# A change to a kernel

A Trainium2 kernel in raw Bass. Each change is traced through the code before it is run; then its result is given, and at the end why.

## The inputs

From the reference program:

~~~python
D_MODEL = 1024
BATCH = 1
SEQ = 256
DEPTH = 2
FOX_HEADS = 8
FOX_HEAD_DIM = 64
FOX_WIDTH = FOX_HEADS * FOX_HEAD_DIM
MLA_HEADS = 8
MLA_NOPE_DIM = 64
MLA_ROPE_DIM = 32
MLA_V_DIM = 64
MLA_WIDTH = MLA_HEADS * MLA_V_DIM
D_MIX = FOX_WIDTH + MLA_WIDTH
Q_LORA_RANK = 256
KV_LORA_RANK = 128
ROPE_THETA = 10000.0
IN_WIDTH = 3 * FOX_WIDTH + FOX_HEADS + Q_LORA_RANK + KV_LORA_RANK + MLA_ROPE_DIM
Q_BLOCK = 128
N_GROUPS = 8
EXPERTS_PER_GROUP = 4
N_EXPERTS = N_GROUPS * EXPERTS_PER_GROUP
TOP_K_IN_GROUP = 2
D_EXPERT = 256
EXPERT_BLOCK = 128
NORM_EPS = 1e-6
MIX_WIDTH = D_MODEL // 2
RET_HEAD_DIM = 128
RET_HEADS = MIX_WIDTH // RET_HEAD_DIM
RET_CHUNK = 128
ROPE_BASE = 10000.0
RWKV_HEAD_DIM = 64
RWKV_HEADS = MIX_WIDTH // RWKV_HEAD_DIM
DECAY_LORA = 64
AAA_LORA = 64
GATE_LORA = 128
CONV_WIDTH = 3
N_BRANCHES = 3
RET_COLS = 4 * MIX_WIDTH
RWKV_COLS = 3 * MIX_WIDTH + DECAY_LORA + AAA_LORA + GATE_LORA
CONV_COLS = 3 * MIX_WIDTH
N_GROUPS_2 = 4
TOP_K = 2
def setup_inputs(seed=0):
    out = dict(first_inputs(seed))
    for name, value in second_inputs(seed + 1).items():
        if name != "x":
            out[name + "_2"] = value
    return out
def setup_inputs(seed=0):
    import zlib
    import numpy as np
    out = dict(_drawn_inputs(seed))
    spreads = {}
    factors = {'q_norm': 2.889,
     'norm1_g_2': 3.206,
     'norm2_g_2': 3.994,
     'final_norm_g_2': 8.601,
     'b_ada_2': 2.672,
     'b_gate_2': 8.0,
     'ret_gn_g_2': 8.0,
     'rwkv_k_k_2': 17.804,
     'rwkv_gn_g_2': 29.979,
     'b_router_group_2': 22.755,
     'b_router_expert_2': 7.081}
    for name, (base, spread) in spreads.items():
        noise = np.random.default_rng([zlib.crc32(name.encode()), seed]).standard_normal(out[name].shape)
        drawn = base * np.exp(spread * noise) if base else spread * noise
        out[name] = __import__('jax').numpy.asarray(drawn.astype(out[name].dtype))
    for name, factor in factors.items():
        out[name] = (out[name] * factor).astype(out[name].dtype)
    return out
~~~

## The kernel

This version passes the check below. Parts that the changes do not touch are left out, as marked.

~~~python
from contextlib import ExitStack
import numpy as np
import concourse.bass as bass
from concourse import mybir
F32 = mybir.dt.float32
I32 = mybir.dt.int32
ALU = mybir.AluOpType
ACT = mybir.ActivationFunctionType
AX = mybir.AxisListType.X
P = 128
L = 2
T = 256
TT = T // P
# ... lines 14 to 21 left out
NE = 32
# ... lines 23 to 85 left out
R1_N, R2_N = NG1 + NE, NG2 + NE
# ... lines 87 to 92 left out
def build(nc, dram, out):
    ctx = ExitStack()
    with ctx:
# ... lines 96 to 119 left out
        arena = sb("arena", [P, 22016])
# ... lines 121 to 698 left out
        def head_rms_out(l, ada, extra_in):
# ... lines 700 to 705 left out
            nr1 = NG1 + NE
# ... lines 707 to 1624 left out
        QUAD = 4
        NQ = NE // QUAD
        ROUNDS = T // WIN
        ITEMS = NQ + 2 * T // WIN
        xtok = ar(0, TT, D)
        Xw = xnT[:, 0:4, :].rearrange("p a (b s) -> p (a b) s", s=P)
        Yw = xnT[:, 4:8, :].rearrange("p a t -> p (a t)")
# ... lines 1632 to 1634 left out
        gwT = ar(4096, T)
        rank_tab = ar(4352, ROUNDS * NE * TT)
        gate_tab = ar(4864, (NQ + 1) * QUAD * TT)
        extra = [ar(5632 + SLOT * i, SLOT) for i in range(4)]
        RANK_AT, GATE_AT, LOADS_AT, QUAD_AT, LAST_AT = (i * (ITEMS + 1) for i in range(5))
        def moe(tag, feed, n0, f, extra_in, early, ng, gain, shift, gate_col, after):
            epg = NE // ng
            nr = ng + NE
            ft = f // P
            shared = f < MW
            per_turn = 3 * QUAD * f // MW
            n_gu = QUAD if shared else 2 * QUAD
# ... lines 1647 to 1650 left out
            onehot_ready, low_gathered, high_gathered, low_taken, high_taken, silu_ready, hid_made, hid_turned, hidT_ready, gw_ready, gw_turned, gwT_ready, y1_done, y1_taken, y0_taken, sum_ready = (
                sem(f"{tag}_{n}") for n in ("onehot", "xlow", "xhigh", "xlowtaken", "xhightaken", "silu", "hid", "hidturned", "hidT", "gw", "gwturned", "gwT", "y1", "y1taken", "y0taken", "sum"))
# ... lines 1653 to 1667 left out
            z, zs, ez, sel = (ar(at + 200 + 64 * i, TT, NE) for i in range(4))
            v8 = ar(at + 520, TT, 8)
            d21 = ar(at + 540, TT, 1)
            count = ar(at + 560, NE)
            most, rounds, cum = (ar(at + 600 + 8 * i, NQ) for i in range(3))
            more = ar(at + 640, NQ, ROUNDS - 1)
            past = ar(at + 720, ITEMS + 1, NQ)
# ... lines 1675 to 1681 left out
            def items(eng):
                return eng.value_load(meta[0:1, 0:1], min_val=NQ, max_val=ITEMS)
# ... lines 1684 to 1687 left out
            with nc.Block() as block:
                @block.sync
                def _(sp):
# ... lines 1691 to 1702 left out
                    if per_turn == RING:
                        for q in range(1, NQ):
# ... lines 1705 to 1708 left out
                        past_end = sp.value_load(offs[0:1, LAST_AT + NQ - 1:LAST_AT + NQ], min_val=0, max_val=ITEMS * per_turn) + per_turn
                    else:
                        n_items = items(sp)
                        q = sp.value_load(offs[0:1, QUAD_AT + 1:QUAD_AT + 2], min_val=0, max_val=NQ - 1)
                        for n in range(per_turn):
                            sp.wait_ge(w_used(), per_turn + (n0 + n - RING + 1) - (held if n < RING else 0))
                            fetch(q, n)
                        with sp.Fori(2, n_items) as it:
                            q = sp.value_load(offs[0:1, bass.ds(QUAD_AT + it, 1)], min_val=0, max_val=NQ - 1)
                            for n in range(per_turn):
                                sp.wait_ge(w_used(), it * per_turn + (n0 + n - RING + 1))
                                fetch(q, n)
                        past_end = n_items * per_turn
                    if after:
                        ahead = first_chunks(*after)
                        for n in range(RING):
                            sp.wait_ge(w_used(), past_end + (n0 + n - RING + 1))
                            load_early(sp, n, place(r0 + n), *ahead[n])
                @block.tensor
                def _(pe):
                    def turn_tokens(t):
                        for i in range(2):
                            for k in range(4):
                                last = nc.tensor.transpose(bank[(6, 7, 0, 1)[2 * t + i]][:, P * k:P * k + P], hT[:, 4 * i + k, P * t:P * t + P], K("ident"))
                            last.then_inc(tok_turned, 1)
                    turn_tokens(0)
                    turn_tokens(1)
                    pe.wait_ge(sel_ready, 1)
                    tri = K("tri")
                    o = bank[5]
                    nc.tensor.matmul(o[:, 0:NE], tri[:, 0:P], sel[:, 0, :], start=True, stop=True)
                    nc.tensor.matmul(o[:, NE:2 * NE], K("ones"), sel[:, 0, :], start=True, stop=False)
                    nc.tensor.matmul(o[:, NE:2 * NE], tri[:, T + P:2 * T], sel[:, 1, :], start=False, stop=True)
                    for t in range(TT):
                        last = nc.tensor.matmul(o[:, 2 * NE:3 * NE], K("ones"), sel[:, t, :], start=t == 0, stop=t == TT - 1)
                    last.then_inc(rank_ready, 1)
                    def gather():
                        for d in range(KT):
                            for t in range(TT):
                                last = nc.tensor.matmul(gather_banks[d // 4][:, P * (d % 4):P * (d % 4) + P], xtok[:, t, P * d:P * d + P], onehot[:, t, :],
                                                        start=t == 0, stop=t == TT - 1)
                            if d == 3:
                                last.then_inc(low_gathered, 1)
                        last.then_inc(high_gathered, 1)
                    def combine(ready=None, ds=range(KT)):
                        for d in ds:
                            last = nc.tensor.matmul(bank[d // 2][:, T * (d % 2):T * (d % 2) + T], Yw[:, P * d:P * d + P], gwT, start=False, stop=ready is not None, skip_group_check=True)
                            if ready is not None and d % 2:
                                last.then_inc(ready, 1)
                    pe.wait_ge(tok_taken, 4)
                    for b in range(4):
                        nc.tensor.matmul(bank[b][:, 0:1], K("ones"), K("zeros"), start=True, stop=False, skip_group_check=True)
                    pe.wait_ge(onehot_ready, 1)
                    gather()
                    def item(it, more, first_item=False):
                        if first_item:
                            loads = 0
                        elif per_turn == RING:
                            loads = pe.value_load(offs[0:1, bass.ds(LOADS_AT + it, 1)], min_val=0, max_val=16 * NQ)
                        else:
                            loads = it * (16 * per_turn // RING)
                        def here(n):
                            if first_item and n >= kept:
                                pe.wait_ge(extra_in, 16 * extras)
                                return extra[spots[n - kept]]
                            if first_item and held:
                                pe.wait_ge(w_loaded((n0 + n) % RING), 16 * ((n0 + n) // RING + 1))
                                return ring[:, place(n0 + n), :]
                            pe.wait_ge(w_loaded(slot(n)), loads + 16 * ((r0 + n) // RING + 1))
                            return ring[:, place(r0 + n), :]
                        pe.wait_ge(low_taken, it + 1)
                        pe.wait_ge(y1_taken, it + 1)
                        for o, first in ((gate_bank, 0),) if shared else ((gate_bank, 0), (up_bank, QUAD)):
                            if first:
                                pe.wait_ge(y0_taken, it + 1)
                            for k in range(KT):
                                if k == 4 and first == 0:
                                    pe.wait_ge(high_taken, it + 1)
                                n = first + k // 2
                                if k % 2 == 0:
                                    w = here(n)
                                for e in range(QUAD):
                                    at = MW * (QUAD * (k % 2) + e)
                                    last = nc.tensor.matmul(o[rows(e), :], Xw[:, k, rows(e)], w[:, at:at + MW], start=k == 0, stop=k == KT - 1)
# ... lines 1793 to 1800 stand in the diff
                        pe.wait_ge(hid_made, it + 1)
                        for j in range(ft):
                            last = nc.tensor.transpose(gate_bank[:, P * j:P * j + P], hid[:, P * j:P * j + P], K("ident"))
                        last.then_inc(hid_turned, 1)
                        pe.wait_ge(gw_ready, it + 1)
                        for t in range(TT):
                            last = nc.tensor.transpose(y0_bank[:, P * t:P * t + P], gw[:, t, :], K("ident"))
                        last.then_inc(gw_turned, 1)
                        pe.wait_ge(hidT_ready, it + 1)
                        pe.wait_ge(gwT_ready, it + 2)
                        for j in range(ft):
                            n = n_gu + j
                            w = here(n)
                            for half, o in ((1, y1_bank), (0, y0_bank)):
                                for e in range(QUAD):
                                    at = D * e + MW * half
                                    last = nc.tensor.matmul(o[rows(e), :], hidT[:, j, rows(e)], w[:, at:at + MW], start=j == 0, stop=j == ft - 1)
                                if half == 1 and j == ft - 1:
                                    last.then_inc(y1_done, 1)
                            last.then_inc(w_used(), 1)
                    item(0, True, True)
                    pe.wait_ge(tables_ready, 1)
                    n_items = items(pe)
                    with pe.Fori(1, n_items - 1) as it:
                        item(it, True)
                    item(n_items - 1, False)
                    pe.wait_ge(y1_taken, n_items + 1)
                    combine(sum_ready, range(4, 8))
                    pe.wait_ge(y0_taken, n_items + 1)
                    combine(sum_ready, range(4))
                    norm_sums(pe, norms, bank[4], PAIRS)
                @block.scalar
                def _(act):
                    def take_token(i):
                        act.wait_ge(tok_turned, i + 1)
                        nc.scalar.activation(xtok[:, i // 2, MW * (i % 2):MW * (i % 2) + MW], bank[(6, 7, 0, 1)[i]][:, :], ACT.Copy, scale=root_tok[:, i // 2:i // 2 + 1]).then_inc(tok_taken, 1)
                    def take_low():
                        for d in range(4):
                            at_d = gather_banks[0][:, P * d:P * d + P]
                            if shift is None:
                                last = nc.scalar.activation(Xw[:, d, :], at_d, ACT.Copy, scale=gain[:, d:d + 1])
                            else:
                                last = nc.scalar.activation(Xw[:, d, :], at_d, ACT.Identity, scale=gain[:, d:d + 1], bias=shift[:, d:d + 1])
                        last.then_inc(low_taken, 1)
                    for i in range(4):
                        take_token(i)
                    nc.scalar.preload_act_table(ACT.Exp)
                    act.wait_ge(gs_ready, 1)
                    nc.scalar.activation(ge, gs, ACT.Exp).then_inc(ge_ready, 1)
                    act.wait_ge(zs_ready, 2)
                    nc.scalar.activation(ez, zs, ACT.Exp).then_inc(ze_ready, 1)
                    nc.scalar.activation(d21, d21, ACT.Exp).then_inc(ze_ready, 1)
                    act.wait_ge(tok_taken, 4)
                    nc.scalar.copy(spare[:, 0:1], K("zeros")).then_inc(y1_taken, 1)
                    act.wait_ge(low_gathered, 1)
                    take_low()
                    nc.scalar.preload_act_table(ACT.Silu)
                    def item(it, more):
                        used(act, it, QUAD - 1)
                        nc.scalar.activation(silu[:, 0:f], gate_bank[:, 0:f], ACT.Silu).then_inc(silu_ready, 1)
                        if more:
                            act.wait_ge(low_gathered, it + 2)
                            take_low()
                        act.wait_ge(hid_turned, it + 1)
                        nc.scalar.copy(hidT[:, 0:ft, :], gate_bank[:, 0:f].rearrange("p (j s) -> p j s", j=ft)).then_inc(hidT_ready, 1)
                        act.wait_ge(y1_done, it + 1)
                        nc.scalar.copy(Yw[:, MW:D], y1_bank[:, :]).then_inc(y1_taken, 1)
                    item(0, True)
                    act.wait_ge(tables_ready, 1)
                    n_items = items(act)
                    with act.Fori(1, n_items - 1) as it:
                        item(it, True)
                    item(n_items - 1, False)
                    norm_squares(act, norms, bank[4], order=PAIRS)
                @block.gpsimd
                def _(pool):
                    nc.gpsimd.memset(gate_tab[:, NE * TT:(NQ + 1) * QUAD * TT], 0.0)
                    nc.gpsimd.memset(gwT, 0.0)
                    nc.gpsimd.memset(Yw, 0.0).then_inc(gwT_ready, 1)
                    if shared:
                        pool.wait_ge(tables_ready, 1)
                        last_item = pool.value_load(offs[0:1, LAST_AT:LAST_AT + 1], min_val=0, max_val=ITEMS * per_turn)
                        for n in range(EXTRA1):
                            pool.wait_ge(extra_in, 16 * extras)
                            pool.wait_ge(w_used(), last_item + (n0 + n + 1))
                            nc.gpsimd.tensor_copy(ring[:, place(r0 + n), :], extra[spots[n]]).then_inc(w_loaded(slot(n)), 16)
                @block.vector
                def _(dve):
                    then = step(dve, s_dve)
                    def slots_of(ranks):
                        return nc.vector.tensor_tensor(onehot.rearrange("p t (e s) -> p t e s", e=QUAD), iota.unsqueeze(1).unsqueeze(1).broadcast_to([P, TT, QUAD, WIN]),
                                                       ranks.rearrange("p (t e) -> p t e", t=TT).unsqueeze(3).broadcast_to([P, TT, QUAD, WIN]), ALU.is_equal).then_inc(onehot_ready, 1)
                    def weigh(gates):
                        return nc.vector.tensor_tensor(gw.rearrange("p t (e s) -> p t e s", e=QUAD), onehot.rearrange("p t (e s) -> p t e s", e=QUAD),
                                                       gates.rearrange("p (t e) -> p t e", t=TT).unsqueeze(3).broadcast_to([P, TT, QUAD, WIN]), ALU.mult).then_inc(gw_ready, 1)
                    def take_high():
                        for d in range(4, KT):
                            at_d = gather_banks[1][:, P * (d - 4):P * (d - 4) + P]
                            if shift is None:
                                last = nc.vector.tensor_scalar(Xw[:, d, :], at_d, gain[:, d:d + 1], None, ALU.mult)
                            else:
                                last = nc.vector.tensor_scalar(Xw[:, d, :], at_d, gain[:, d:d + 1], shift[:, d:d + 1], ALU.mult, ALU.add)
                        last.then_inc(high_taken, 1)
                    def by_quad(x):
                        return x.rearrange("p t (q e) -> p t q e", e=QUAD)
                    o = bank[4]
                    if shift is None:
                        then(nc.vector.tensor_tensor(lg, o[:, 0:TT * nr].rearrange("p (t n) -> p t n", t=TT), root_tok.unsqueeze(2).broadcast_to([P, TT, nr]), ALU.mult))
                    else:
                        for t in range(TT):
                            then(nc.vector.scalar_tensor_tensor(lg[:, t, :], o[:, nr * t:nr * t + nr], root_tok[:, t:t + 1], route_base, ALU.mult, ALU.add))
                    g, e = lg[:, :, 0:ng], lg[:, :, ng:nr]
                    then(nc.vector.tensor_reduce(gtop, g, AX, ALU.max))
                    nc.vector.tensor_tensor(gs, g, gtop.broadcast_to([P, TT, ng]), ALU.subtract).then_inc(gs_ready, 1)
                    dve.wait_ge(gs_ready, 1)
                    then(nc.vector.tensor_scalar(pen, gs, 0.0, -BIG, ALU.is_lt, ALU.mult))
                    then(nc.vector.tensor_tensor(z.rearrange("p t (g e) -> p t g e", g=ng), e.rearrange("p t (g e) -> p t g e", g=ng),
                                                 pen.unsqueeze(3).broadcast_to([P, TT, ng, epg]), ALU.add))
                    for t in range(TT):
                        then(nc.vector.max(v8[:, t, :], z[:, t, :]))
                    nc.vector.tensor_tensor(sel, z, v8[:, :, 1:2].broadcast_to([P, TT, NE]), ALU.is_ge).then_inc(sel_ready, 1)
                    nc.vector.tensor_tensor(zs, z, v8[:, :, 0:1].broadcast_to([P, TT, NE]), ALU.subtract).then_inc(zs_ready, 1)
                    nc.vector.tensor_tensor(d21, v8[:, :, 1:2], v8[:, :, 0:1], ALU.subtract).then_inc(zs_ready, 1)
                    dve.wait_ge(sel_ready, 1)
                    dve.wait_ge(rank_ready, 1)
                    then(nc.vector.tensor_tensor(rank_tab[:, 0:NE * TT].rearrange("p (q t e) -> p t q e", t=TT, e=QUAD), by_quad(bank[5][:, 0:2 * NE].rearrange("p (t e) -> p t e", t=TT)),
                                                 by_quad(sel), ALU.mult))
                    slots_of(rank_tab[:, 0:QUAD * TT])
                    nc.vector.tensor_copy(count, bank[5][:, 2 * NE:3 * NE]).then_inc(y0_taken, 1)
                    dve.wait_ge(ge_ready, 1)
                    then(nc.vector.tensor_reduce(gsum, ge, AX, ALU.add))
                    dve.wait_ge(ze_ready, 2)
                    then(nc.vector.scalar_tensor_tensor(coef, d21, 1.0, gsum, ALU.add, ALU.mult))
                    then(nc.vector.reciprocal(coef, coef))
                    then(nc.vector.tensor_tensor(ez, ez, coef.broadcast_to([P, TT, NE]), ALU.mult))
                    then(nc.vector.tensor_tensor(gate_tab[:, 0:NE * TT].rearrange("p (q t e) -> p t q e", t=TT, e=QUAD), by_quad(ez), by_quad(sel), ALU.mult))
                    dve.wait_ge(onehot_ready, 1)
                    weigh(gate_tab[:, 0:QUAD * TT])
                    dve.wait_ge(high_gathered, 1)
                    take_high()
                    dve.wait_ge(y0_taken, 1)
                    then(nc.vector.tensor_reduce(most, count.rearrange("p (q e) -> p q e", e=QUAD), AX, ALU.max))
                    then(nc.vector.tensor_scalar(most, most, 1.0 / WIN, None, ALU.mult))
                    then(nc.vector.tensor_tensor(more, most.unsqueeze(2).broadcast_to([P, NQ, ROUNDS - 1]), iota[:, 0:ROUNDS - 1].unsqueeze(1).broadcast_to([P, NQ, ROUNDS - 1]), ALU.is_gt))
                    then(nc.vector.tensor_reduce(rounds, more, AX, ALU.add))
                    then(nc.vector.tensor_scalar(rounds, rounds, 1.0, None, ALU.add))
                    then(nc.vector.tensor_tensor_scan(cum, K("ones")[:, 0:NQ], rounds, 0.0, ALU.mult, ALU.add))
                    then(nc.vector.tensor_tensor(past, iota[:, 0:ITEMS + 1].unsqueeze(2).broadcast_to([P, ITEMS + 1, NQ]), cum.unsqueeze(1).broadcast_to([P, ITEMS + 1, NQ]), ALU.is_gt))
                    then(nc.vector.tensor_reduce(quad_of, past, AX, ALU.add))
                    then(nc.vector.tensor_tensor(past, past, rounds.unsqueeze(1).broadcast_to([P, ITEMS + 1, NQ]), ALU.mult))
                    then(nc.vector.tensor_reduce(before_it, past, AX, ALU.add))
                    then(nc.vector.scalar_tensor_tensor(before_it, iota[:, 0:ITEMS + 1], -1.0, before_it, ALU.add, ALU.subtract))
                    nc.vector.tensor_scalar(offs[:, GATE_AT:GATE_AT + ITEMS + 1], quad_of, float(QUAD * TT), None, ALU.mult)
                    nc.vector.tensor_scalar(offs[:, LOADS_AT:LOADS_AT + ITEMS + 1], quad_of, 16.0, None, ALU.mult)
                    nc.vector.tensor_copy(offs[:, QUAD_AT:QUAD_AT + ITEMS + 1], quad_of)
                    nc.vector.tensor_scalar(offs[:, LAST_AT:LAST_AT + NQ], cum, -1.0, float(per_turn), ALU.add, ALU.mult)
                    nc.vector.tensor_copy(meta[:, 0:1], cum[:, NQ - 1:NQ])
                    then(nc.vector.tensor_scalar(quad_of, quad_of, float(QUAD * TT), None, ALU.mult))
                    for r in range(1, ROUNDS):
                        nc.vector.tensor_scalar(rank_tab[:, NE * TT * r:NE * TT * (r + 1)], rank_tab[:, 0:NE * TT], float(-WIN * r), None, ALU.add)
                    then(nc.vector.scalar_tensor_tensor(offs[:, RANK_AT:RANK_AT + ITEMS + 1], before_it, float(NE * TT), quad_of, ALU.mult, ALU.add))
                    nc.vector.memset(spare[:, 1:2], 0.0).then_inc(tables_ready, 1)
                    dve.wait_ge(tables_ready, 1)
                    def item(it, more):
                        if more:
                            dve.wait_ge(low_gathered, it + 1)
                            dve.wait_ge(high_gathered, it + 1)
                            dve.wait_ge(gw_ready, it + 1)
                            off = dve.value_load(offs[0:1, bass.ds(RANK_AT + it + 1, 1)], min_val=0, max_val=NE * TT * ROUNDS - QUAD * TT)
                            slots_of(rank_tab[:, bass.ds(off, QUAD * TT)])
                        dve.wait_ge(silu_ready, it + 1)
                        used(dve, it, n_gu - 1)
                        up_at = f if shared else 0
                        nc.vector.tensor_tensor(hid[:, 0:f], up_bank[:, up_at:up_at + f], silu[:, 0:f], ALU.mult).then_inc(hid_made, 1)
                        if more:
                            dve.wait_ge(high_gathered, it + 2)
                            take_high()
                        dve.wait_ge(gw_turned, it + 1)
                        nc.vector.tensor_copy(gwT, y0_bank[:, 0:T]).then_inc(gwT_ready, 1)
                        if more:
                            off = dve.value_load(offs[0:1, bass.ds(GATE_AT + it + 1, 1)], min_val=0, max_val=NE * TT)
                            dve.wait_ge(onehot_ready, it + 2)
                            weigh(gate_tab[:, bass.ds(off, QUAD * TT)])
                        used(dve, it, per_turn - 1)
                        nc.vector.tensor_copy(Yw[:, 0:MW], y0_bank[:, :]).then_inc(y0_taken, 1)
                    n_items = items(dve)
                    with dve.Fori(0, n_items - 1) as it:
                        item(it, True)
                    item(n_items - 1, False)
                    for i in range(KT):
                        d = 2 * PAIRS[i // 2] + i % 2
                        dve.wait_ge(sum_ready, i // 2 + 1)
                        y = bank[d // 2][:, T * (d % 2):T * (d % 2) + T]
                        if gate_col is None:
                            last = nc.vector.tensor_tensor(hT[:, d, :], hT[:, d, :], y, ALU.add)
                        else:
                            last = nc.vector.scalar_tensor_tensor(hT[:, d, :], y, gate_col[:, d:d + 1], hT[:, d, :], ALU.mult, ALU.add)
                        last.then_inc(norms[0], 1)
        def next_layer(last_used):
            now = sets[turn[0]]
            nums = sorted(s.num for s in layer_sems + now["loaded"] + [now["used"], now["vec_in"]])
            firsts = [n for n in nums if n - 1 not in nums]
            lasts = [n for n in nums if n + 1 not in nums]
            with nc.Block() as block:
                @block.sync
                def _(sp):
                    for a, b in zip(firsts, lasts):
                        sp.sem_clear(range(a, b + 1))
            turn[0] = 1 - turn[0]
            base[0] = place(last_used)
        def final_norm1():
            norms = norm_sems("nf")
            with nc.Block() as block:
                @block.scalar
                def _(act):
                    norm_squares(act, norms, bank[0])
                @block.tensor
                def _(pe):
                    norm_sums(pe, norms, bank[0])
                @block.vector
                def _(dve):
                    norm_scale(dve, norms[0], VG("final_norm"), hT)
        def store():
            scaled, stored = sem("nf2_scaled"), sem("out_stored")
            with nc.Block() as block:
                @block.vector
                def _(dve):
                    norm_scale(dve, scaled, VG("final_norm_g_2"), hT)
                @block.sync
                def _(sp):
                    for i in range(4):
                        sp.wait_ge(scaled, 2 * i + 2)
                        sp.dma_start(out[:, 2 * i:2 * i + 2, :], hT[:, 2 * i:2 * i + 2, :]).then_inc(stored, 16)
                    sp.wait_ge(stored, 64)
        setup()
        for l in range(L):
            with ExitStack() as stack:
                owners.append(stack)
                layer_sems.clear()
                ada = ada_sems()
                project1(l, ada)
                attention()
                extra_in = sem("extra_in")
                head_rms_out(l, ada, extra_in)
                moe("e1", lambda q, n: dram["w_exp1"][l, 6 * q + n], MOE1, F1, extra_in, (2,), NG1, gains[:, 1, :], None, None, (1, 1) if l + 1 < L else (2, 0))
                next_layer(MOE1)
                owners.pop()
        final_norm1()
        for l in range(L):
            with ExitStack() as stack:
                owners.append(stack)
                layer_sems.clear()
                project2(l)
                rwkv_solve()
                merge(l)
                extra_in = sem("extra_in")
                project_out2(l, extra_in)
                moe("e2", lambda q, n: dram["w_exp2"][l, q * 12 + n], MOE2, F2, extra_in, (0, 1, 3), NG2, gains[:, 1, :], mod[:, 24:32], mod[:, 40:48], (2, l + 1) if l + 1 < L else None)
                next_layer(MOE2 - EXTRA2)
                owners.pop()
        store()
# ... lines 2062 to 2120 left out
~~~

## The check

Each version is built for the chip and then run in the instruction-level simulator with its race detector on. The run must end, and the outputs must be finite and agree with the reference within bounds. A version can fail by a data race, a semaphore race, a deadlock, NaN or inf, wrong values, a read of memory that it has not written, or a refusal by the build. The simulator fills memory that was never written with NaN and refuses most reads of bytes that still belong to an earlier tile. The race detector takes semaphore waits and drains, with what follows from them, as order. Queue order serves between TensorE's matmuls and transposes, except in the row-tile case below; on another engine it does not order a compute instruction's write after an earlier compute instruction's read, whatever the distance. It also counts as data races, when nothing orders them, two engines on one PSUM bank and 32-partition quadrant, reads included; two matmuls from different row tiles of one tiling mode into one bank and quadrant; and two Pool instructions in which different Q7 cores both read or both write the same 16 partitions, the cores being counted from each operand's start partition. A wait on an engine's compute instruction covers its earlier compute instructions. Most reads of SBUF or PSUM bytes last written under another tensor's name are refused, padding included.

## Change 1, to the kernel above

~~~diff
--- before.py
+++ after.py
@@ -1793,8 +1793,9 @@
                                 if k % 2:
                                     last.then_inc(w_used(), 1)
                         pe.wait_ge(y0_taken, it + 1)
-                        pe.wait_ge(gwT_ready, it + 1)
-                        combine()
+                        if not first_item:
+                            pe.wait_ge(gwT_ready, it + 1)
+                            combine()
                         if more:
                             pe.wait_ge(onehot_ready, it + 2)
                             gather()
~~~

### Trace

1. One hunk, in the PE `item`, after the gate/up matmuls. `pe.wait_ge(gwT_ready, it + 1)` and `combine()` now run only when `first_item` is false. Touched: the wait `gwT_ready >= 1` of item 0, the reads of `Yw` and `gwT`, and the first accumulation into banks 0 to 3. `pe.wait_ge(y0_taken, it + 1)` stays. No shape, index or operand is new.

2. Are the sums in banks 0 to 3 still right? Before `gather()`, four matmuls with `start=True` write column 0 of each bank on 128 partitions, with `K("zeros")` as the moving operand. The Trainium skill's PSUM page says `first_mm` clears the written bits of the whole 2 KiB bank in each written quadrant, and that a later matmul without it overwrites where the bit is clear. Formerly item 0 combined the zeroed `Yw` and `gwT`: zeros into 512 columns. Now the first `combine()` is in item 1. Column 0 has its bit set over a zero and adds; columns 1 to 511 have clear bits and are overwritten with item 0's contribution. Item 2 adds. The values agree, for there are at least NQ = 8 items.

3. Is any contribution lost? Item 1 combines item 0's `Yw` and `gwT`, item n-1 combines item n-2's, and the final `combine(sum_ready, ...)` takes the last. Item 0's combine carried zeros only. Nothing is lost.

4. Counts of `gwT_ready`. Pool gives +1 on `nc.gpsimd.memset(Yw, 0.0)`, after the memsets of `gate_tab` and `gwT`. DVE gives +1 per item on `nc.vector.tensor_copy(gwT, y0_bank[:, 0:T])`. Item 0 of PE later waits for `it + 2` = 2, which needs Pool's and DVE's first increments. DVE's next increment needs `gw_turned >= 2`, which PE issues only in item 1. So the value 2 cannot be reached without Pool. Item 1 waits for 2 and then 3; the last item n-1 waits for n and n+1. There is no deadlock, and no second DVE increment can replace Pool's.

5. Which orders leaned on the removed wait? In the old code: Pool memsets, `gwT_ready` 1, PE combine, PE `hid_turned` and the two transposes with `last.then_inc(gw_turned, 1)`, then DVE `wait_ge(gw_turned, 1)` and its write of `gwT`. That chain put Pool's zeroing of `gwT` before DVE's write. Now PE reaches `gw_turned` = 1 with no Pool wait behind it.

6. Does another chain order Pool before that DVE write? PE's waits on the way are `sel_ready`, `tok_taken`, `onehot_ready`, `low_taken`, `y1_taken`, `high_taken`, `y0_taken`, `w_used`-side loads through `here(n)`, `hid_made` and `gw_ready`. Their printed increments come from DVE and ACT; the loads and `extra_in` belong to fetches. Pool's only other increments in this block are the `w_loaded(slot(n))` copies when `shared`, which follow `w_used() >= last_item + ...`, well after item 0. DVE's own waits in item 0 before that write are `low_gathered`, `high_gathered`, `gw_ready`, `silu_ready`, `used(...)`, `gw_turned`: PE, ACT or DVE. `tables_ready` is incremented by DVE. Pool never waits before its memsets, and a block start barrier would not order the memsets against DVE either.

7. The pair is therefore Pool `memset(gwT, 0.0)` on the 256 columns at 4096, and DVE `tensor_copy(gwT, ...)` on the same columns and partitions: two engines, both writing. The Trainium skill's overview says engines are independent processors and synchronise only through semaphores. If the memset landed later, item 0's weights would be zeroed; normally it is early, yet nothing proves it.

8. `Yw` compared: ACT writes `Yw[:, MW:D]` after `y1_done` 1, which PE raises only after `gwT_ready >= 2`. That includes Pool's +1, so it stays ordered. DVE's `Yw[:, 0:MW]` waits on the last `used`, also behind the value 2. Both close.

9. `gate_tab`: DVE fills columns 0 to 63 and Pool zeroes 64 to 71, which are disjoint. Item 0 fetches the table for item 1, an earlier quad than the zero tail, so no overlap arises there.

10. The increments by Pool and DVE are now mutually unordered before the wait for 2, though both are required. The unordered writes to `gwT` occur at the same DVE instruction and are the firmer fault. The arithmetic would be right on a usual schedule; the forecast is a data race on `gwT` in item 0 of the first `moe`.

Verdict before the run: it fails with a data race (chance of passing: 7 in 100).

### Result

The version failed with a data race.

~~~text
RaceCondition: Single-core race (core 0)
WRITE(arena) without proper synchronization with prior op WRITE(arena) which is Pool instruction #41, but this WRITE is only synchronized with Pool instructions through #39.
Prior Instruction I-1994 :  PL Memset out=[dt.float32@arena_set+4096:[[22016, 128], [1, 256]]] mode=Const constant=0 
Current Instruction I-2160 : DVE TensorCopy wait:S[e1_gwturned]>=R[DVE_tmp_2120] out=[dt.float32@arena_set+4096:[[22016, 128], [1, 256]]] in=[dt.float32@bank5_set:[[512, 128], [1, 256]]]  update:S[e1_gwT]++1
~~~

## Trying a fix

Step 7 names this pair, by the chain of step 5: Pool instruction #41 is the `gwT` memset at arena 4096, I-2160 is DVE's `tensor_copy` behind `e1_gwturned`, covered only through Pool #39. Item 0 needs the `gwT_ready` wait back; `combine()` stays skipped.

~~~diff
--- before.py
+++ after.py
@@ -1794,6 +1794,6 @@
                                     last.then_inc(w_used(), 1)
                         pe.wait_ge(y0_taken, it + 1)
+                        pe.wait_ge(gwT_ready, it + 1)
                         if not first_item:
-                            pe.wait_ge(gwT_ready, it + 1)
                             combine()
                         if more:
~~~

In item 0 only Pool can raise `gwT_ready` to 1, so PE's `gw_turned` increment, and DVE's copy behind it, follow all three memsets. DVE's `gwT_ready` increment then follows Pool's too. All counts equal the passing kernel's, and Pool waits for nothing before its memsets. The remaining risk is the skipped zero combine: banks 0 to 3 now rely on item 1 to overwrite columns 1 to 511, where the bits are clear. Chance of passing: 95 in 100.

The patched version passed the check.

The run confirms that the restored wait closes the race, with item 0's `combine()` still skipped; no chip run was made of the patched version. The fault is cured, since PE's `gw_turned` increment again follows Pool's memsets. Given up is the dropped wait: PE's `gather()` in item 0 still stands behind Pool. The same wait directly before the `gw` transposes would leave `gather()` free, which no run tested.

## Why change 1 failed

The deciding rule is in the check's text and in the Trainium skill's architecture overview: engines run in parallel, and only semaphore waits and what follows from them order writes of two engines. Before the change, the wait that announced the zeroes for `combine()` also ordered the overwrite of `gwT`. PE's wait for 2 comes after the transposes, too late for that. A chip could be harmed by the failing version: a late memset would zero item 0's gates before item 1's `combine()` uses them (not run).

The trace in hindsight. The forecast was right, by the true cause; steps 5 to 7 decided it. One detail is false: step 6 puts Pool's `w_loaded` copies well after item 0. `last_item` is read from the first LAST_AT column, `(cum[0] - 1) * per_turn`, which is 0 when the first quad takes one round. Beyond `tables_ready` and `extra_in`, Pool then waits only for chunk n of item 0. The conclusion stands, and the message agrees with it. The result settles the doubt whether some unseen wait covered the memset. The unordered increments of step 10 are no fault by themselves: the wait for 2 counts both. The patched version orders them all the same, through PE's wait for 1. Its pass also bears out steps 2 and 3: the sums stay right without item 0's combine.

To carry over. When a wait is dropped together with the work it guarded, list every later read or write, on any engine, that was ordered only through that wait, including overwrites of the buffer whose initial fill it announced.
